# A change to a kernel

A Trainium2 kernel in raw Bass. Each change is traced through the code before it is run; then its result is given, and at the end why.

## The inputs

From the reference program:

~~~python
D_MODEL = 1024
BATCH = 1
SEQ = 256
DEPTH = 2
DEC_BATCH = 1
DEC_SEQ = 512
PAST_LEN = 128
GRID_W = 64
HEAD_DIM = 64
AXIAL_DIM = HEAD_DIM // 2
GQA_HEADS = 8
GQA_KV_HEADS = 2
GQA_GROUP = GQA_HEADS // GQA_KV_HEADS
DIFF_HEADS = 4
DIFF_V_DIM = 2 * HEAD_DIM
GQA_Q = GQA_HEADS * HEAD_DIM
GQA_KV = GQA_KV_HEADS * HEAD_DIM
DIFF_QK = DIFF_HEADS * 2 * HEAD_DIM
DIFF_V = DIFF_HEADS * DIFF_V_DIM
MIX_WIDTH = GQA_Q + DIFF_V
IN_WIDTH = GQA_Q + 2 * GQA_KV + 2 * DIFF_QK + DIFF_V
SPLITS = (GQA_Q, GQA_Q + GQA_KV, GQA_Q + 2 * GQA_KV, GQA_Q + 2 * GQA_KV + DIFF_QK, GQA_Q + 2 * GQA_KV + 2 * DIFF_QK)
D_FF = ((8 * D_MODEL + 3 * 256 - 1) // (3 * 256)) * 256
ROPE_THETA = 10000.0
Q_BLOCK = 128
NORM_EPS = 1e-6
DIFF_NORM_EPS = 1e-5
kernel_name = "hybrid_gqa_axial_diffattn_encoder"
_drawn_inputs = setup_inputs
def setup_inputs(seed: int = 0) -> dict:
    key = jax.random.key(seed)
    ks = jax.random.split(key, 18)
    f32 = jnp.float32
    def gain(k, shape):
        return 1.0 + 0.02 * jax.random.normal(k, shape, f32)
    return {
        "x_prompt": jax.random.normal(ks[0], (BATCH, SEQ, D_MODEL), f32),
        "x_sample": jax.random.normal(ks[1], (DEC_BATCH, DEC_SEQ, D_MODEL), f32),
        "w_in": jax.random.normal(ks[2], (DEPTH, D_MODEL, IN_WIDTH), f32) * D_MODEL ** -0.5,
        "w_out": jax.random.normal(ks[3], (DEPTH, MIX_WIDTH, D_MODEL), f32) * MIX_WIDTH ** -0.5,
        "attn_norm": gain(ks[4], (DEPTH, D_MODEL)),
        "gqa_q_norm": gain(ks[5], (DEPTH, HEAD_DIM)),
        "gqa_k_norm": gain(ks[6], (DEPTH, HEAD_DIM)),
        "diff_lambda_q1": 0.1 * jax.random.normal(ks[7], (DEPTH, HEAD_DIM), f32),
        "diff_lambda_k1": 0.1 * jax.random.normal(ks[8], (DEPTH, HEAD_DIM), f32),
        "diff_lambda_q2": 0.1 * jax.random.normal(ks[9], (DEPTH, HEAD_DIM), f32),
        "diff_lambda_k2": 0.1 * jax.random.normal(ks[10], (DEPTH, HEAD_DIM), f32),
        "diff_sub_norm": gain(ks[11], (DEPTH, DIFF_V_DIM)),
        "ffn_norm": gain(ks[12], (DEPTH, D_MODEL)),
        "w_gate_up": jax.random.normal(ks[13], (DEPTH, D_MODEL, 2 * D_FF), f32) * D_MODEL ** -0.5,
        "w_down": jax.random.normal(ks[14], (DEPTH, D_FF, D_MODEL), f32) * D_FF ** -0.5,
        "final_norm": gain(ks[15], (D_MODEL,)),
    }
def setup_inputs(seed=0):
    import zlib
    import numpy as np
    out = dict(_drawn_inputs(seed))
    spreads = {}
    factors = {'gqa_q_norm': 8.0,
     'gqa_k_norm': 8.0,
     'diff_lambda_q2': 4.136,
     'diff_sub_norm': 3.656,
     'ffn_norm': 3.2,
     'final_norm': 2.842}
    for name, (base, spread) in spreads.items():
        noise = np.random.default_rng([zlib.crc32(name.encode()), seed]).standard_normal(out[name].shape)
        drawn = base * np.exp(spread * noise) if base else spread * noise
        out[name] = __import__('jax').numpy.asarray(drawn.astype(out[name].dtype))
    for name, factor in factors.items():
        out[name] = (out[name] * factor).astype(out[name].dtype)
    return out
~~~

## The kernel

This version passes the check below. Parts that the changes do not touch are left out, as marked.

~~~python
import concourse.bass as bass
from concourse import mybir
from contextlib import ExitStack
F32 = mybir.dt.float32
F32R = mybir.dt.float32r
BF16 = mybir.dt.bfloat16
F16 = mybir.dt.float16
ALU = mybir.AluOpType
ACT = mybir.ActivationFunctionType
AX = mybir.AxisListType
P = 128
D = 1024
KT = D // P
T_PROMPT, T_SAMPLE = 2, 4
T = T_PROMPT + T_SAMPLE
TOK = T * P
HALF_TOK = TOK // 2
# ... lines 18 to 32 left out
SPLIT_CHUNKS = CHUNKS_IN + 6
# ... lines 34 to 43 left out
GROUPS = [2, 4, 4, 4, 4, 4]
FIRST = [sum(GROUPS[:_g]) for _g in range(len(GROUPS))]
LAST_G = len(GROUPS) - 1
assert sum(GROUPS) == FT
GROUP = 4
SEVEN = [_g for _g in range(LAST_G) if GROUPS[_g] == 4]
PLAIN = [_j for _g in range(len(GROUPS)) if _g not in SEVEN for _j in range(FIRST[_g], FIRST[_g] + GROUPS[_g])]
# ... lines 51 to 53 left out
T1, T2, T3, T4 = range(4)
# ... lines 55 to 59 left out
def group_before(j):
    return FIRST.index(j) - 1 if j and j in FIRST else None
def width(g):
    return 14 if g in SEVEN else 2 * GROUPS[g]
# ... lines 64 to 88 left out
def slots(j):
    if j % 2 == 0:
        return 2, 3
    return (1, 0) if group_before(j - 1) in SEVEN else (0, 1)
# ... lines 93 to 111 left out
for _j in range(FT):
# ... lines 113 to 115 left out
    if _g in SEVEN:
# ... lines 117 to 132 left out
for _g in SEVEN:
    for _i, (_b, _t) in enumerate([(B11, None), (B11, T1), (B11, T2), (B22, None), (B12, T3), (B21, None), (B21, T4)]):
        for _k in range(2):
            _r = seven_operand(_g, _i, _k)
            SOURCE[_r] = (DOWN_BUFFER[_b], ("down", _g, _b), _k * COLS, None)
            if _t is not None:
                DOWN_MADE[_r] = 4 * SEVEN.index(_g) + _t
for _g, _n in enumerate(GROUPS):
    for _c in range(2):
        for _k in range(0 if _g in SEVEN else _n):
# ... lines 143 to 146 left out
for _r in range(down_operand(LAST_G, 0, 0)):
    _last = any(_r == down_operand(_g, _c, _n - 1) for _g, _n in enumerate(GROUPS) if _g not in SEVEN for _c in range(2))
    _seven = any(_r == seven_operand(_g, _i, 1) for _g in SEVEN for _i in range(7))
    USED_AT.append((USED_AT[-1] if USED_AT else 0) + (T if _last else 3 if _seven else 0 if _r == OUT_R - 1 else 1))
ADDED_AT = [4 * T + sum(21 if _h in SEVEN else 2 * T for _h in range(_g)) for _g in range(len(GROUPS) + 1)]
FIRST_AT = {PRODUCT_1[_j] + (2 if group_before(_j - 1) in SEVEN else 0): _j for _j in range(2, FT)}
# ... lines 153 to 170 left out
def build(nc, x_prompt, x_sample, w_in, w_out, gqa_q_norm, gqa_k_norm, lam_vectors, sub_gains, gains, w_gate_up,
          w_down, ident_c, rope_c, laminit_c, y_prompt, y_sample):
    ctx = ExitStack()
    with ctx:
# ... lines 175 to 180 left out
            def at(self, l, k):
                return l * self.per + (self.credit + 1 + k)
# ... lines 183 to 240 left out
        with ExitStack() as ffn:
# ... lines 242 to 249 left out
            with ExitStack() as sevens:
                act_raw = sb("act_raw", [P, GROUP, TOK], F32, sevens)
                act_sum = sb("act_sum", [P, 2, HALF_TOK], F32, sevens)
# ... lines 253 to 277 left out
        def act_quarter(half, second):
            return act_raw[:, 2 * second:2 * second + 2, half * HALF_TOK:(half + 1) * HALF_TOK]
        def part_source(i):
            return [act_quarter(0, 0), act_sum[:, :, :], act_quarter(0, 0), act_sum[:, :, :], act_quarter(1, 0),
                    act_quarter(0, 1), act_quarter(1, 1)][i]
# ... lines 283 to 311 left out
        w_lo_done = Signal("w_lo_done", SPLIT_CHUNKS)
# ... lines 313 to 370 left out
        down_t = Signal("down_t", 4 * len(SEVEN))
        first_sum = Signal("first_sum", len(SEVEN))
        later_sums = Signal("later_sums", 3 * len(SEVEN))
        part_hi_done = Signal("part_hi_done", 7 * len(SEVEN))
        part_lo_done = Signal("part_lo_done", 7 * len(SEVEN))
# ... lines 376 to 410 left out
        def loaded(l, s, what):
            return (l * len(LOADS[s]) + (LOADS[s].index(what) + 1)) * 16
        def down_added(g, c, t):
            return ADDED_AT[g] + c * T + down_order(c).index(t)
# ... lines 415 to 418 left out
        def tile_left(l, j):
            if j in PLAIN:
                return actT_lo_done.sem, actT_lo_done.at(l, PLAIN.index(j))
# ... lines 422 to 428 left out
        def at(i, n=1):
            return bass.ds(i, n)
# ... lines 431 to 442 left out
        def _(sp):
            load_x(sp, 0)
            sp.dma_start(ident[:, :], ident_c).then_inc(ident_loaded.sem, 16)
            def load(l, n, src, k, cols):
# ... lines 447 to 450 left out
                elif n >= RAW:
                    sp.wait_ge(w_lo_done.sem, w_lo_done.at(l, n - RAW))
                sp.dma_start(w_raw[n % RAW][:, :].rearrange("p (k c) -> p k c", k=k),
                             src.rearrange("l p k c -> (l p) k c")).then_inc(w_loaded[n % RAW].sem, 16)
            def load_tile(l, j):
                for u in range(2):
# ... lines 457 to 459 left out
                    elif j == 1:
                        sp.wait_ge(w_lo_done.sem, w_lo_done.at(l, SPLIT_CHUNKS - RAW + u))
                    elif group_before(j - 1) in SEVEN:
                        g = group_before(j - 1)
                        if u:
                            sp.wait_ge(down_t.sem, down_t.at(l, 4 * SEVEN.index(g) + T4))
# ... lines 466 to 489 left out
            def load_seven(l, g):
                f0 = FIRST[g]
                for b, kk, c in ((B22, 2, 1), (B11, 0, 0), (B12, 0, 1), (B21, 2, 0)):
                    s = DOWN_BUFFER[b]
                    if b == B22 and g == SEVEN[0]:
# ... lines 495 to 501 left out
                    else:
                        sp.wait_ge(ff_lo.sem, ff_lo.at(l, seven_operand(g, 3, 1)))
                        sp.wait_ge(down_t.sem, down_t.at(l, 4 * SEVEN.index(g) + T3))
# ... lines 505 to 507 left out
            for l in range(L):
# ... lines 509 to 512 left out
                        n += 1
                        if l == 0 and n <= RAW:
                            for t in ((3,), (4, 5))[n - 1]:
                                load_x(sp, t)
                for kk, c in ((0, 0), (2, 0), (0, 1), (2, 1), (4, 0), (6, 0), (4, 1), (6, 1)):
                    load(l, n, wout[at(l), :, kk:kk + 2, c * COLS:(c + 1) * COLS], 2, COLS)
                    n += 1
                for j in range(FT):
                    load_tile(l, j)
                    if group_before(j) in SEVEN:
                        load_seven(l, group_before(j))
                    elif group_before(j) is not None:
                        load_down(l, group_before(j))
                load_down(l, LAST_G)
            for t in range(T):
                dst = y_prompt[0, t * P:(t + 1) * P, :] if t < T_PROMPT else \
                    y_sample[0, (t - T_PROMPT) * P:(t - T_PROMPT + 1) * P, :]
                sp.wait_ge(h_ready.sem, h_ready.at(L, t))
                sp.dma_start(dst, h_row[:, t % 3, :]).then_inc(y_stored[t % 3].sem, 16)
            for s in range(3):
# ... lines 533 to 542 stand in the diff
                pool.dma_start(sub_all[:, :], sub_gains).then_inc(const_loaded.sem, 16)
                pool.dma_start(rope[:, :, :, :], rope_c).then_inc(const_loaded.sem, 16)
            pool.memset(neg_half[:, :], -0.5).then_inc(pool_consts.sem, 1)
            pool.memset(eps_col[:, :], EPS).then_inc(pool_consts.sem, 1)
            def inverse_rms(l, e, sums, sums_ready, mean, mean_ready, out, out_ready, eps):
                pool.wait_ge(sums_ready.sem, sums_ready.at(l, e))
                pool.tensor_tensor(mean, sums, eps, ALU.add).then_inc(mean_ready.sem, 1)
                pool.wait_ge(mean_ready.sem, mean_ready.at(l, e))
                pool.tensor_tensor(out, mean, neg_half[:, 0:out.shape[1]], ALU.pow).then_inc(out_ready.sem, 1)
            def row_rms(l, m, t):
                e = T + POS[t] if m else t
                c = slice(t, t + 1)
                inverse_rms(l, e, ss[:, c], ss_done, ms[:, c], ms_done, rstd[:, c], rstd_done, eps_col[:, 0:1])
# ... lines 556 to 563 stand in the diff
                pool.tensor_tensor(r2[:, 0:COLS], r2[:, COLS:D], r1[:, 0:COLS], ALU.subtract).then_inc(s34_done.sem, 1)
            def fourth_row(l, p):
                r1 = h_rows[:, p, :]
                pool.wait_ge(block_tr.sem, block_tr.at(l, EVENT[A12, p]))
                pool.tensor_tensor(r1[:, COLS:D], r1[:, COLS:D], r1[:, 0:COLS],
                                   ALU.subtract).then_inc(s34_done.sem, 1)
            def first_combinations(l, j):
                gs, us = slots(j)
                gate, up = raw_of(gs), raw_of(us)
                pool.wait_ge(ff_loaded[us].sem, loaded(l, us, ("up", j)))
                pool.wait_ge(ff_lo.sem, ff_lo.at(l, operand(j, 1)))
                pool.tensor_tensor(gate[:, 0:COLS], up[:, 0:COLS], gate[:, 0:COLS],
                                   ALU.subtract).then_inc(t_done.sem, 1)
                pool.wait_ge(t_done.sem, t_done.at(l, combination(j, 0)))
                pool.tensor_tensor(up[:, 0:COLS], up[:, COLS:2 * COLS], up[:, 0:COLS],
                                   ALU.subtract).then_inc(t_done.sem, 1)
            def second_combinations(l, j):
                gs, us = slots(j)
                gate, up = raw_of(gs), raw_of(us)
                pool.wait_ge(ff_lo.sem, ff_lo.at(l, operand(j, 5)))
                pool.tensor_tensor(gate[:, 0:COLS], up[:, COLS:2 * COLS], gate[:, 0:COLS],
                                   ALU.subtract).then_inc(t_done.sem, 1)
                pool.wait_ge(t_done.sem, t_done.at(l, combination(j, 2)))
# ... lines 587 to 606 stand in the diff
                pool.wait_ge(qk_hi_done.sem, qk_hi_done.at(l, p * 4 + (2 * part + i)))
                pool.tensor_tensor(lo[:, cols], one(qkT[:, at(b), cols]), hi[:, cols].bitcast(F32),
                                   ALU.subtract).then_inc(qk_split.sem, 1)
            def split_both(l, p, part, i, b):
                cols = PARTS[part]
                hi = (q_hi, k_hi)[i]
                pool.wait_ge(scores_done.sem, scores_done.at(l, ((p - 1) * T + (5 if part else 1)) * 2 + 1))
                pool.tensor_copy(hi[:, cols], one(qkT[:, at(b), cols])).then_inc(qk_hi_done.sem, 1)
                split_low(l, p, part, i, b)
            def chunk_low(l, n):
                pool.wait_ge(w_hi_done.sem, w_hi_done.at(l, n))
                pool.tensor_tensor(w_lo[n % SPLIT][:, :], w_raw[n % RAW][:, :], w_hi[n % SPLIT][:, :].bitcast(F32),
                                   ALU.subtract).then_inc(w_lo_done.sem, 1)
            def split_chunk(l, n):
                pool.wait_ge(w_loaded[n % RAW].sem, (l * (CHUNKS // RAW) + n // RAW + 1) * 16)
                pool.wait_ge(USED[n - SPLIT][0].sem, USED[n - SPLIT][0].at(l, USED[n - SPLIT][1]))
                pool.tensor_copy(w_hi[n % SPLIT][:, :], w_raw[n % RAW][:, :]).then_inc(w_hi_done.sem, 1)
                chunk_low(l, n)
            def head_rms(l, p, t):
                c = slice(t, t + 1)
                inverse_rms(l, (p - 4) * T + t, oss[:, c], oss_done, oms[:, c], oms_done, orstd[:, c], orstd_done,
                            eps_row[:, c])
                pool.wait_ge(orstd_done.sem, orstd_done.at(l, (p - 4) * T + t))
                pool.wait_ge(o_taken.sem, o_taken.at(l, (p - 4) * T + t))
                pool.tensor_scalar(mix[:, t, :], mix[:, t, :], orstd[:, c], None, ALU.mult).then_inc(mix_diff.sem, 1)
# ... lines 632 to 637 stand in the diff
                for g in range(2):
                    heads = PROJ[g][3]
                    for t in range(T):
                        e = g * T + t
                        b = t % 2
                        if e >= 2:
                            pool.wait_ge(scaled.sem, scaled.at(l, e - 2))
                        inverse_rms(l, e, hss[:, b, 0:heads], hss_done, hms[:, b, 0:heads], hms_done,
                                    hrstd[:, b, 0:heads], hrstd_done, eps_col[:, 0:heads])
                for part in range(2):
                    split_low(l, 0, part, 0, 0)
                    split_low(l, 0, part, 1, 8)
                for p in range(4):
                    for part in range(2):
                        split_both(l, p + 1, part, 0, p + 1)
                        split_both(l, p + 1, part, 1, 8 + (p + 1) // 2 if p < 3 else 10)
                    if p < 2:
                        split_chunk(l, CHUNKS_IN + p)
                for p in range(4, PAIRS):
                    for t in range(T):
                        head_rms(l, p, t)
                        if p == 5 and t in (3, 4):
                            chunk_low(l, CHUNKS_IN + t - 1)
                        if t in (0, 2) and p < PAIRS - 1:
                            split_low(l, p + 1, t // 2, 0, p + 1)
                            split_low(l, p + 1, t // 2, 1, p + 7)
                row_rms(l, 1, 0)
                row_rms(l, 1, 1)
                row_rms(l, 1, 3)
                third_row(l, 0)
                row_rms(l, 1, 4)
                fourth_row(l, 0)
                third_row(l, 1)
                row_rms(l, 1, 2)
                fourth_row(l, 1)
                first_combinations(l, 0)
                row_rms(l, 1, 5)
                first_combinations(l, 1)
# ... lines 676 to 685 stand in the diff
            norm(L, 0)
        @block.scalar
        def _(act):
            def high(l, n0, turn, used, event):
                act.wait_ge(w_loaded[n0 % RAW].sem, (l * (CHUNKS // RAW) + (turn + 1)) * 16)
                if used is not None:
                    act.wait_ge(used.sem, used.at(l, event))
                act.activation(w_hi[n0 % SPLIT][:, :], w_raw[n0 % RAW][:, :], ACT.Copy).then_inc(w_hi_done.sem, 1)
            def high_at(l, n):
                if n < SPLIT:
                    used, event = (last_used, n - len(LAST_USED)) if l else (None, 0)
                else:
                    used, event = USED[n - SPLIT]
                high(l, n, (n if n < CHUNKS_IN + 4 else n + 2) // RAW, used, event)
            def output_high(l, r):
                n = CHUNKS_IN + 4 + r // 2
                act.wait_ge(w_loaded[n % RAW].sem, (l * (CHUNKS // RAW) + n // RAW + 1) * 16)
                act.activation(ring_of(r)[0], w_raw[n % RAW][:, r % 2 * COLS:(r % 2 + 1) * COLS],
                               ACT.Copy).then_inc(ff_hi.sem, 1)
            def operand_high(l, r):
                s, what, off, made = SOURCE[r]
                act.wait_ge(ff_loaded[s].sem, loaded(l, s, what))
                if made is not None:
                    act.wait_ge(t_done.sem, t_done.at(l, made))
                if r in DOWN_MADE:
                    act.wait_ge(down_t.sem, down_t.at(l, DOWN_MADE[r]))
                if r < RING - 1:
                    act.wait_ge(late_used.sem, late_used.at(l, r - OUT_R))
                elif r == RING - 1:
                    act.wait_ge(out_done.sem, out_done.at(l, 2 * T - 2))
                elif r - RING == OUT_R - 1:
                    act.wait_ge(out_done.sem, out_done.at(l, 2 * T - 1))
                else:
                    act.wait_ge(ff_used.sem, ff_used.at(l, USED_AT[r - RING] - 1))
                act.activation(ring_of(r)[0], raw_of(s)[:, off:off + COLS], ACT.Copy).then_inc(ff_hi.sem, 1)
# ... lines 721 to 828 left out
            def part_high(l, g, i):
                e = SEVEN.index(g)
                if i >= 2:
                    act.wait_ge(ff_used.sem, seven_used(l, g, i - 2))
                elif e:
                    act.wait_ge(ff_used.sem, seven_used(l, g - 1, 6 - i))
                if i == 0:
                    act.wait_ge(act_ready.sem, act_ready.at(l, FIRST[g] + 1))
                elif i == 1:
                    act.wait_ge(first_sum.sem, first_sum.at(l, e))
                elif i in (2, 3, 4):
                    act.wait_ge(later_sums.sem, later_sums.at(l, 3 * e + (1, 2, 0)[i - 2]))
                act.activation(part_hi[:, i % 2, :, :], part_source(i), ACT.Copy).then_inc(part_hi_done.sem, 1)
# ... lines 842 to 937 left out
            for l in range(L):
# ... lines 939 to 979 left out
                operand_high(l, OUT_R + 13)
                operand_high(l, OUT_R + 14)
                silu_second(l, 0)
                operand_high(l, OUT_R + 15)
                act_high(l, 0)
                for j in range(2, FT - 1):
                    s = stage_start(j)
                    if j > 2:
                        keep_u2(l, j - 1)
                    operand_high(l, s + 5)
                    keep_p1(l, j)
                    operand_high(l, s + 6)
                    keep_u3(l, j - 1)
                    operand_high(l, s + 7)
                    g = group_before(j)
                    if g in SEVEN:
                        operand_high(l, s + 8)
                        part_high(l, g, 0)
                        silu_first(l, j)
# ... lines 999 to 1011 stand in the diff
                    silu_first(l, j)
                    operand_high(l, s + 8)
                    operand_high(l, s + 9)
                    silu_second(l, j - 1)
                    operand_high(l, s + 10)
                    operand_high(l, s + 11)
                    if j - 1 in PLAIN:
                        act_high(l, j - 1)
                    if group_before(j) is not None:
                        for i in range(2 * GROUPS[group_before(j)]):
                            operand_high(l, s + (12 + i))
                s = stage_start(FT - 1)
                keep_u2(l, FT - 2)
                operand_high(l, s + 5)
                keep_p1(l, FT - 1)
                operand_high(l, s + 6)
                keep_u3(l, FT - 2)
                operand_high(l, s + 7)
                operand_high(l, s + 8)
# ... lines 1031 to 1056 left out
        def _(dve):
            def low(l, n0, n):
                dve.wait_ge(w_hi_done.sem, w_hi_done.at(l, n))
                dve.tensor_tensor(w_lo[n0 % SPLIT][:, :], w_raw[n0 % RAW][:, :], w_hi[n0 % SPLIT][:, :].bitcast(F32),
                                  ALU.subtract).then_inc(w_lo_done.sem, 1)
            def normed_row(l, m, t, free, free_value):
                dve.wait_ge(rstd_done.sem, rstd_done.at(l, T + POS[t] if m else t))
                if free is not None:
                    dve.wait_ge(free.sem, free_value)
                dst = h_rows[:, t, :] if m else h_row[:, t % 3, :]
                dve.scalar_tensor_tensor(dst, x[:, t, :], rstd[:, t:t + 1], gain[:, :], ALU.mult,
                                         ALU.mult).then_inc(h_ready.sem, 1)
            def late_row(l, t):
                if l < L:
                    normed_row(l, 0, t, h_tr, h_tr.at(l, 2 * (t - 3) + 1))
                else:
                    normed_row(l, 0, t, y_stored[t % 3], 16)
            def first_combinations(l, j):
# ... lines 1075 to 1078 left out
                dve.tensor_tensor(gate[:, 0:COLS], up[:, 0:COLS], gate[:, 0:COLS],
                                   ALU.subtract).then_inc(t_done.sem, 1)
                dve.wait_ge(t_done.sem, t_done.at(l, combination(j, 0)))
                dve.tensor_tensor(up[:, 0:COLS], up[:, COLS:2 * COLS], up[:, 0:COLS],
                                   ALU.subtract).then_inc(t_done.sem, 1)
            def second_combinations(l, j):
# ... lines 1085 to 1089 left out
                dve.tensor_tensor(gate[:, 0:COLS], up[:, COLS:2 * COLS], gate[:, 0:COLS],
                                   ALU.subtract).then_inc(t_done.sem, 1)
                dve.wait_ge(t_done.sem, t_done.at(l, combination(j, 2)))
                dve.wait_ge(ff_lo.sem, ff_lo.at(l, operand(j, 2)))
                dve.tensor_tensor(gate[:, COLS:2 * COLS], gate[:, COLS:2 * COLS], gate[:, 0:COLS],
                                   ALU.subtract).then_inc(t_done.sem, 1)
            def operand_low(l, r):
                s, off = (r // 2 % RAW, r % 2 * COLS) if r < OUT_R else (SOURCE[r][0], SOURCE[r][2])
                hi, lo = ring_of(r)
                dve.wait_ge(ff_hi.sem, ff_hi.at(l, r))
                dve.tensor_tensor(lo, raw_of(s)[:, off:off + COLS], hi.bitcast(F32),
                                  ALU.subtract).then_inc(ff_lo.sem, 1)
                if r in FIRST_AT:
                    first_combinations(l, FIRST_AT[r])
                elif r in PRODUCT_5[1:]:
                    second_combinations(l, PRODUCT_5.index(r))
            def block_low(l, e):
# ... lines 1107 to 1109 left out
                dve.tensor_tensor(lo, bank[:, BLOCK_BANK[e], :].rearrange("p (k q) -> p k q", q=P), hi.bitcast(F32),
                                  ALU.subtract).then_inc(block_lo.sem, 1)
            def early_rows(l, p):
# ... lines 1113 to 1117 left out
                dve.tensor_tensor(r1[:, 0:COLS], s1_row(p), r1[:, 0:COLS], ALU.subtract).then_inc(s12_done.sem, 1)
# ... lines 1119 to 1139 left out
            def act_low(l, j):
                k = j % GROUP
                dve.wait_ge(actT_hi_done.sem, actT_hi_done.at(l, PLAIN.index(j)))
                dve.tensor_tensor(actT_lo[:, k, :], gate_pair(j), actT_hi[:, k, :].bitcast(F32),
                                  ALU.subtract).then_inc(actT_lo_done.sem, 1)
            def transposed_low(l, t):
                for b in range(2):
                    e = 2 * t + b
                    dve.wait_ge(hT_hi_done.sem, hT_hi_done.at(l, e))
                    dst = (slice(None), slice(4 * b, 4 * b + 4), slice(t * P, (t + 1) * P))
                    dve.tensor_tensor(hT_lo[dst], bank[:, BANK_T + b, :].rearrange("p (k q) -> p k q", q=P),
                                      hT_hi[dst].bitcast(F32), ALU.subtract).then_inc(hT_lo_done.sem, 1)
            def add_down(l, g, c, t):
                o = down_order(c).index(t)
                dve.wait_ge(ff_used.sem, ff_used.at(l, USED_AT[down_operand(g, c, GROUPS[g] - 1)] - T + o))
                xs = x[:, t, c * COLS:(c + 1) * COLS]
                dve.tensor_tensor(xs, xs, bank[:, DOWN_BANK[t], :], ALU.add).then_inc(x_added.sem, 1)
            def down_combination(l, g, t):
                e = 4 * SEVEN.index(g)
                if t == T1:
                    dve.wait_ge(ff_loaded[1].sem, loaded(l, 1, ("down", g, B12)))
                    dve.wait_ge(ff_lo.sem, ff_lo.at(l, seven_operand(g, 0, 1)))
                    out, a, b = 0, 1, 0
                elif t == T3:
                    dve.wait_ge(down_t.sem, down_t.at(l, e + T1))
                    out, a, b = 1, 4, 1
                elif t == T2:
                    dve.wait_ge(ff_loaded[4].sem, loaded(l, 4, ("down", g, B22)))
                    dve.wait_ge(ff_lo.sem, ff_lo.at(l, seven_operand(g, 1, 1)))
                    out, a, b = 0, 4, 0
                else:
                    dve.wait_ge(ff_lo.sem, ff_lo.at(l, seven_operand(g, 5, 1)))
                    out, a, b = 4, 4, 0
                dve.tensor_tensor(raw_of(out)[:, :], raw_of(a)[:, :], raw_of(b)[:, :],
                                   ALU.subtract).then_inc(down_t.sem, 1)
            def sum_first(l, g):
# ... lines 1176 to 1181 stand in the diff
                dve.tensor_tensor(part_lo[:, i % 2, :, :], part_source(i), hi, ALU.subtract).then_inc(part_lo_done.sem, 1)
            def add_seven(l, g, i, m):
                half, c = QUARTER[i]
                dve.wait_ge(ff_used.sem, ff_used.at(l, USED_AT[seven_operand(g, i, 1)] - 3 + m))
                if i == 3:
                    dve.wait_ge(x_added.sem, x_added.at(l, seven_added(g, 2, m)))
                xs = x[:, 3 * half + m, c * COLS:(c + 1) * COLS]
                dve.tensor_tensor(xs, xs, bank[:, (DOWN_W if i % 2 else DOWN_X)[m], :], ALU.add).then_inc(x_added.sem, 1)
            def add_last(l, u):
                dve.wait_ge(last_done.sem, last_done.at(l, u))
                c = last_halves(u // 2)[u % 2]
                xs = x[:, u // 2, c * COLS:(c + 1) * COLS]
                dve.tensor_tensor(xs, xs, bank[:, LAST_BANK[u % T], :], ALU.add).then_inc(x_added.sem, 1)
            def value_place(g, t):
                if g == G_KV:
                    return slice(0, P), bank[:, t, P:2 * P], v_rest_kv[t % 2]
                return slice(P, P + DIFF_V), bank[:, t, :], v_rest_dv[t % 2]
            def value_rest(l, g, t):
                e = t if g == G_KV else T + t
# ... lines 1201 to 1204 left out
                dve.tensor_tensor(rest, src, v[0][:, t, cols], ALU.subtract).then_inc(v_rest.sem, 1)
            def third_part(l, g, t):
# ... lines 1207 to 1209 left out
                dve.tensor_tensor(v[2][:, t, cols], rest, v[1][:, t, cols], ALU.subtract).then_inc(v2_done.sem, 1)
# ... lines 1211 to 1292 left out
            def probT_low(l, e, t, h, b, scale):
                nk = seq_of(t)[1] // P
                dve.wait_ge(pT_hi[h].sem, pT_hi[h].at(l, e))
                dve.scalar_tensor_tensor(probT[:, b, 1, 0:nk, :],
                                         bank[:, BANK_PT + b, 0:nk * P].rearrange("p (k q) -> p k q", q=P), scale,
                                         probT[:, b, 0, 0:nk, :], ALU.mult, ALU.subtract).then_inc(pT_lo[h].sem, 1)
            def mixT_low(l, p, part, gqa, e=0):
# ... lines 1300 to 1303 left out
                if gqa:
                    i = dve.tensor_tensor(dst, bank[:, mix_bank(e), 0:n * P], hi, ALU.subtract)
                else:
                    i = dve.scalar_tensor_tensor(dst, bank[:, mix_bank(e), 0:n * P], sub_gain[:, :], hi, ALU.mult,
                                                 ALU.subtract)
# ... lines 1309 to 1372 left out
            def lambdas():
                dve.wait_ge(lam_loaded.sem, 16)
                dve.wait_ge(laminit_loaded.sem, 16)
                pairs = lam_in[:, :, :, :].rearrange("p (s a) l d -> p s a (l d)", a=2)
                dve.tensor_tensor(lam_prod[:, :, :, :].rearrange("p s l d -> p s (l d)"), pairs[:, :, 0, :],
                                  pairs[:, :, 1, :], ALU.mult).then_inc(lam_step.sem, 1)
                dve.wait_ge(lam_step.sem, 1)
                dve.tensor_reduce(lam_sum[:, :, :], lam_prod[:, :, :, :], AX.X, ALU.add).then_inc(lam_step.sem, 1)
                dve.wait_ge(lam_exp_done.sem, 1)
                dve.tensor_tensor(lam_dif[:, :], lam_exp[:, 1, :], lam_exp[:, 0, :], ALU.subtract).then_inc(lam_step.sem, 1)
                dve.wait_ge(lam_step.sem, 3)
                dve.tensor_tensor(lam_dif[:, :], lam_dif[:, :], laminit[:, 0, :], ALU.subtract).then_inc(lam_step.sem, 1)
                dve.wait_ge(lam_step.sem, 4)
                dve.tensor_scalar(lam_s[:, 0, :], lam_dif[:, :], -1.0, 1.0, ALU.mult, ALU.max).then_inc(lam_step.sem, 1)
                dve.wait_ge(lam_step.sem, 5)
                dve.tensor_tensor(lam_s[:, 0, :], lam_s[:, 0, :], lam_dif[:, :], ALU.max).then_inc(lam_step.sem, 1)
                dve.wait_ge(lam_step.sem, 6)
                dve.reciprocal(lam_s[:, 1, :], lam_s[:, 0, :]).then_inc(lam_step.sem, 1)
                dve.wait_ge(lam_step.sem, 7)
            dve.sem_inc(mix_gqa.sem, 2)
# ... lines 1393 to 1411 stand in the diff
                for g, (_, _, k, _) in enumerate(PROJ):
                    for c in range(KT // k):
                        if g == G_KV and c == 0:
                            low(l, 2, 2)
                            n += 1
                            continue
                        if g and c < 3:
                            rotate(l, g - 1, 2 * c)
                            rotate(l, g - 1, 2 * c + 1)
                        if c == KT // k - 1:
                            read_projection(l, g)
                        if n + 2 < CHUNKS_IN:
                            low(l, n + 2, n + 2)
                        if g == G_KV:
                            layer_constants(l)
                        n += 1
                row_max(l, 1, 1)
                for e in range(GROUPED):
                    grouped_step(l, e)
                probT_low(l, GROUPED - 1, T - 1, 1, 1, P_SCALE)
# ... lines 1432 to 1435 left out
                low(l, SPLIT_CHUNKS - 2, SPLIT_CHUNKS - 2)
                low(l, SPLIT_CHUNKS - 1, SPLIT_CHUNKS - 1)
# ... lines 1438 to 1443 left out
                normed_row(l, 1, 0, None, None)
                add_to_x(l, 4)
                normed_row(l, 1, 1, None, None)
# ... lines 1447 to 1452 left out
                normed_row(l, 1, 3, None, None)
# ... lines 1454 to 1458 left out
                normed_row(l, 1, 4, None, None)
# ... lines 1460 to 1468 left out
                normed_row(l, 1, 2, None, None)
# ... lines 1470 to 1477 left out
                normed_row(l, 1, 5, None, None)
# ... lines 1479 to 1498 left out
                up_first(l, 0)
                gated(l, 0)
                act_low(l, 0)
                for j in range(2, FT - 1):
                    s = stage_start(j)
                    operand_low(l, s + 4)
                    operand_low(l, s + 5)
                    up_second(l, j - 1)
                    operand_low(l, s + 6)
                    g = group_before(j)
                    if g in SEVEN:
                        operand_low(l, s + 7)
                        operand_low(l, s + 8)
                        down_combination(l, g, T1)
                        gate_first(l, j)
                        part_low(l, g, 0)
                        operand_low(l, s + 9)
                        operand_low(l, s + 10)
                        down_combination(l, g, T2)
# ... lines 1518 to 1531 stand in the diff
                            operand_low(l, s + (14 + 2 * i))
                            if i == 2:
                                down_combination(l, g, T4)
                        for i in (5, 6):
                            for m in range(3):
                                add_seven(l, g, i, m)
                        continue
                    gate_first(l, j)
                    operand_low(l, s + 7)
                    operand_low(l, s + 8)
                    operand_low(l, s + 9)
                    up_first(l, j - 1)
                    gated(l, j - 1)
                    operand_low(l, s + 10)
                    if j - 1 in PLAIN:
                        act_low(l, j - 1)
                    if g is not None:
                        n = GROUPS[g]
                        for i in range(2 * n):
# ... lines 1551 to 1579 left out
                for t in range(T):
                    add_last(l, 2 * t)
                    if t == T - 1 and l + 1 < L:
                        low(l + 1, 0, 0)
                    add_last(l, 2 * t + 1)
                    if t == T - 1 and l + 1 < L:
                        low(l + 1, 1, 1)
                    if t and l + 1 < L:
                        transposed_low(l + 1, t - 1)
                    if t < 3:
                        normed_row(l + 1, 0, t, None, None)
                    else:
                        late_row(l + 1, t)
# ... lines 1593 to 1595 left out
        def _(pe):
# ... lines 1597 to 1714 left out
            def fill(l, m):
                f, half = divmod(m, 2)
                n = CHUNKS_IN + f // T * 2 + half
                if f % T == 0:
                    pe.wait_ge(w_lo_done.sem, w_lo_done.at(l, n))
# ... lines 1720 to 1752 left out
            for l in range(L):
# ... lines 1754 to 1761 left out
                if l == 0:
                    transpose_rows(l, 0)
                    for t in range(T + 2):
                        if t < T:
                            if t + 1 < T:
                                transpose_rows(l, t + 1)
                            if t == 0:
                                pe.wait_ge(w_lo_done.sem, w_lo_done.at(l, 0))
                            pe.wait_ge(hT_lo_done.sem, hT_lo_done.at(l, 2 * t + 1))
                            proj_product(G_KV, t, 0, 0)
                        if t == 2:
                            pe.wait_ge(w_lo_done.sem, w_lo_done.at(l, 1))
                        if t >= 2:
                            proj_product(G_KV, t - 2, 1, 1)
                else:
                    for t in range(T):
                        if t == 0:
                            pe.wait_ge(w_lo_done.sem, w_lo_done.at(l, 0))
# ... lines 1780 to 1782 left out
                        pe.wait_ge(x_added.sem, x_added.at(l - 1, last_added(T + LAST_BANK.index(t))))
                        proj_product(G_KV, t, 0, 0)
                    pe.wait_ge(w_lo_done.sem, w_lo_done.at(l, 1))
# ... lines 1786 to 1788 left out
                for g in range(1, len(PROJ)):
                    for c in range(4):
                        pe.wait_ge(w_lo_done.sem, w_lo_done.at(l, n))
# ... lines 1792 to 1821 left out
                def output_unit(u):
# ... lines 1823 to 1826 left out
                    for k in range(4, KT):
# ... lines 1828 to 1831 left out
                        else:
                            n = SPLIT_CHUNKS - 2 + (k - 4) // 2
                            b_hi, b_lo = [ap[:, k % 2, :] for ap in chunk(n, 2)]
                            if u == 2:
                                pe.wait_ge(w_lo_done.sem, w_lo_done.at(l, n))
# ... lines 1837 to 1890 left out
                def after_down(j, t):
                    g = group_before(j - (2 if t == 2 else 1))
                    if g in SEVEN:
# ... lines 1894 to 1945 left out
                def down(g):
                    n = GROUPS[g]
                    j = FIRST[g] + n - 1
                    for c in range(2):
                        for k in range(n):
# ... lines 1951 to 1954 left out
                            if c == 0:
                                pe.wait_ge(actT_lo_done.sem, actT_lo_done.at(l, PLAIN.index(FIRST[g] + k)))
# ... lines 1957 to 1971 left out
                def down_seven(g):
                    j = FIRST[g] + 3
                    for i in range(7):
                        pe.wait_ge(part_lo_done.sem, part_lo_done.at(l, 7 * SEVEN.index(g) + i))
                        for k in range(2):
# ... lines 1977 to 1979 left out
                            for m in range(3):
                                b = (DOWN_W if i % 2 else DOWN_X)[m]
                                if k == 0:
                                    if i >= 2:
                                        pe.wait_ge(x_added.sem, x_added.at(l, seven_added(g, i - 2, m)))
                                    elif b in (6, 7):
                                        pe.wait_ge(x_added.sem, x_added.at(
                                            l, down_added(0, 1, m) if g == SEVEN[0] else seven_added(g - 1, 6, m)))
# ... lines 1988 to 2018 left out
                def last_down(t):
# ... lines 2020 to 2022 left out
                    for i, (c, k) in enumerate(order):
# ... lines 2024 to 2028 left out
                        if first:
                            out[c] = last_unit(2 * t + last_halves(t).index(c))
                        if t == 0:
                            pe.wait_ge(ff_lo.sem, ff_lo.at(l, r))
                            pe.wait_ge(actT_lo_done.sem, actT_lo_done.at(l, PLAIN.index(FIRST[LAST_G] + k)))
# ... lines 2034 to 2055 left out
                for j in range(2, FT - 1):
# ... lines 2057 to 2063 left out
                    if group_before(j) in SEVEN:
# ... lines 2065 to 2122 left out
~~~

## The check

Each version is built for the chip and then run in the instruction-level simulator with its race detector on. The run must end, and the outputs must be finite and agree with the reference within bounds. A version can fail by a data race, a semaphore race, a deadlock, NaN or inf, wrong values, a read of memory that it has not written, or a refusal by the build. The simulator fills memory that was never written with NaN and refuses most reads of bytes that still belong to an earlier tile.

## Change 1, to the kernel above

~~~diff
--- before.py
+++ after.py
@@ -533,10 +533,11 @@
                 sp.wait_ge(y_stored[s].sem, 16 * T // 3)
         @block.gpsimd
         def _(pool):
-            def later_loads():
+            def lambda_loads():
                 pool.dma_start(lam_in[:, :, :, :].rearrange("p i l d -> p (i l d)"),
                                row(lam_vectors.rearrange("i l d -> (i l d)"))).then_inc(lam_loaded.sem, 16)
                 pool.dma_start(laminit[:, :, :], laminit_c).then_inc(laminit_loaded.sem, 16)
+            def later_loads():
                 for i, src in enumerate((gqa_q_norm, gqa_k_norm)):
                     pool.dma_start(qk_gain[:, i, :, :].rearrange("p l d -> p (l d)"),
                                    row(src.rearrange("l d -> (l d)"))).then_inc(const_loaded.sem, 16)
@@ -556,8 +557,10 @@
             def norm(l, m):
                 for t in range(T):
                     row_rms(l, m, t)
-                    if l == 0 and t == 2:
-                        later_loads()
+                    if l == 0 and t == 3:
+                        lambda_loads()
+                        pool.wait_ge(w_lo_done.sem, w_lo_done.at(l, 0))
+                        chunk_low(l, 1)
             def third_row(l, p):
                 r1, r2 = h_rows[:, p, :], h_rows[:, p + 3, :]
                 pool.wait_ge(s12_done.sem, s12_done.at(l, 2 * p + 1))
@@ -587,20 +590,6 @@
                 pool.wait_ge(ff_lo.sem, ff_lo.at(l, operand(j, 2)))
                 pool.tensor_tensor(gate[:, COLS:2 * COLS], gate[:, COLS:2 * COLS], gate[:, 0:COLS],
                                    ALU.subtract).then_inc(t_done.sem, 1)
-            def later_sum(l, g, n):
-                e = SEVEN.index(g)
-                if n == 0:
-                    pool.wait_ge(first_sum.sem, first_sum.at(l, e))
-                    out, a, b = act_quarter(1, 0), act_quarter(0, 0), act_quarter(1, 0)
-                elif n == 1:
-                    pool.wait_ge(part_lo_done.sem, part_lo_done.at(l, 7 * e))
-                    pool.wait_ge(later_sums.sem, later_sums.at(l, 3 * e))
-                    out, a, b = act_quarter(0, 0), act_sum[:, :, :], act_quarter(0, 0)
-                else:
-                    pool.wait_ge(part_lo_done.sem, part_lo_done.at(l, 7 * e + 1))
-                    pool.wait_ge(later_sums.sem, later_sums.at(l, 3 * e + 1))
-                    out, a, b = act_sum[:, :, :], act_quarter(0, 1), act_quarter(0, 0)
-                pool.tensor_tensor(out, a, b, ALU.subtract).then_inc(later_sums.sem, 1)
             def split_low(l, p, part, i, b):
                 cols = PARTS[part]
                 hi, lo = ((q_hi, q_lo), (k_hi, k_lo))[i]
@@ -632,6 +621,8 @@
             pool.wait_ge(pool_consts.sem, 2)
             for l in range(L):
                 norm(l, 0)
+                if l == 0:
+                    later_loads()
                 pool.wait_ge(h_ready.sem, h_ready.at(l, T - 1))
                 pool.dma_start(gain[:, :],
                                row(gains[at(l * 2 + 1), :].rearrange("o c -> (o c)"))).then_inc(gain_loaded.sem, 16)
@@ -676,10 +667,6 @@
                 second_combinations(l, 0)
                 third_row(l, 2)
                 fourth_row(l, 2)
-                for g in SEVEN:
-                    later_sum(l, g, 0)
-                    later_sum(l, g, 1)
-                    later_sum(l, g, 2)
                 pool.wait_ge(ff_lo.sem, ff_lo.at(l, seven_operand(SEVEN[-1], 6, 1)))
                 pool.dma_start(gain[:, :],
                                row(gains[at(l * 2 + 2), :].rearrange("o c -> (o c)"))).then_inc(gain_loaded.sem, 16)
@@ -999,13 +986,12 @@
                         operand_high(l, s + 9)
                         operand_high(l, s + 10)
                         silu_second(l, j - 1)
-                        operand_high(l, s + 11)
                         part_high(l, g, 1)
-                        for i in range(12, 15):
+                        for i in range(11, 15):
                             operand_high(l, s + i)
                         for i in range(1, 6):
+                            part_high(l, g, i + 1)
                             operand_high(l, s + (13 + 2 * i))
-                            part_high(l, g, i + 1)
                             operand_high(l, s + (14 + 2 * i))
                         operand_high(l, s + 25)
                         continue
@@ -1176,6 +1162,20 @@
                 dve.wait_ge(act_ready.sem, act_ready.at(l, FIRST[g] + 3))
                 dve.tensor_tensor(act_sum[:, :, :], act_quarter(1, 0), act_quarter(1, 1),
                                   ALU.add).then_inc(first_sum.sem, 1)
+            def later_sum(l, g, n):
+                e = SEVEN.index(g)
+                if n == 0:
+                    dve.wait_ge(first_sum.sem, first_sum.at(l, e))
+                    out, a, b = act_quarter(1, 0), act_quarter(0, 0), act_quarter(1, 0)
+                elif n == 1:
+                    dve.wait_ge(part_lo_done.sem, part_lo_done.at(l, 7 * e))
+                    dve.wait_ge(later_sums.sem, later_sums.at(l, 3 * e))
+                    out, a, b = act_quarter(0, 0), act_sum[:, :, :], act_quarter(0, 0)
+                else:
+                    dve.wait_ge(part_lo_done.sem, part_lo_done.at(l, 7 * e + 1))
+                    dve.wait_ge(later_sums.sem, later_sums.at(l, 3 * e + 1))
+                    out, a, b = act_sum[:, :, :], act_quarter(0, 1), act_quarter(0, 0)
+                dve.tensor_tensor(out, a, b, ALU.subtract).then_inc(later_sums.sem, 1)
             def part_low(l, g, i):
                 hi = part_hi[:, i % 2, :, :].bitcast(F32)
                 dve.wait_ge(part_hi_done.sem, part_hi_done.at(l, 7 * SEVEN.index(g) + i))
@@ -1393,19 +1393,17 @@
             dve.sem_inc(o_taken.sem, 1)
             dve.sem_inc(mixT_lo_done.sem, 1)
             dve.wait_ge(first_gain_loaded.sem, 16)
-            for t in range(3):
+            for t in range(2):
                 normed_row(0, 0, t, None, None)
             for l in range(L):
                 if l == 0:
                     transposed_low(l, 0)
                     low(l, 0, 0)
-                    late_row(l, 3)
-                    transposed_low(l, 1)
-                    late_row(l, 4)
-                    low(l, 1, 1)
-                    transposed_low(l, 2)
-                    late_row(l, 5)
-                    for t in range(3, T):
+                    normed_row(l, 0, 2, None, None)
+                    for t in range(1, 4):
+                        transposed_low(l, t)
+                        late_row(l, t + 2)
+                    for t in range(4, T):
                         transposed_low(l, t)
                     lambdas()
                 n = 0
@@ -1518,14 +1516,17 @@
                         up_first(l, j - 1)
                         gated(l, j - 1)
                         sum_first(l, g)
-                        operand_low(l, s + 11)
+                        later_sum(l, g, 0)
                         part_low(l, g, 1)
-                        down_combination(l, g, T3)
-                        for i in range(12, 15):
+                        later_sum(l, g, 1)
+                        later_sum(l, g, 2)
+                        for i in range(11, 15):
                             operand_low(l, s + i)
                         for i in range(1, 6):
                             add_seven(l, g, i - 1, 0)
                             part_low(l, g, i + 1)
+                            if i == 1:
+                                down_combination(l, g, T3)
                             add_seven(l, g, i - 1, 1)
                             operand_low(l, s + (13 + 2 * i))
                             add_seven(l, g, i - 1, 2)
~~~

### Trace

1. The hunks, in order.
   - Pool loads: `later_loads` loses `lam_in` and `laminit`, which go to `lambda_loads`.
   - `norm`: at l=0, t=3, Pool runs `lambda_loads`, waits for `w_lo_done` and does `chunk_low(l, 1)` (`w_raw`, `w_hi`, `w_lo`).
   - Pool's `later_sum` is removed.
   - `later_loads` now follows `norm(0, 0)`.
   - The Pool loop over SEVEN is removed.
   - ACT: `part_high(1)` moves before `operand_high(s+11)`, and `part_high(i+1)` before the pair s+13+2i, s+14+2i.
   - DVE gains `later_sum` (`act_raw`, `act_sum`, `later_sums`).
   - DVE's layer-0 start: row 2 is written later, and `low(l, 1, 1)` disappears.
   - DVE's seven stage: the sums are inserted, s+11 follows them, and T3 moves behind `part_low(2)`.

2. Is lambda data still loaded before use? `lambdas()` opens with `wait_ge(lam_loaded.sem, 16)` and `wait_ge(laminit_loaded.sem, 16)`. Each semaphore still has its one DMA of 16. The loads into `qk_gain`, `sub_all` and `rope` keep their `const_loaded` increments and are only issued later. Their waiting lines are left out. Pool's norm rows use none of them, so nothing printed makes rows 0 to 5 depend on those loads.

3. Does chunk 1 still get its low part exactly once in layer 0? Pool's `chunk_low(0, 1)` waits for `w_hi_done.at(0, 1)`, subtracts and increments `w_lo_done`. DVE's `low(l, 1, 1)` is gone from the l=0 branch. In layer 1, `low(l + 1, 1, 1)` stands and the Pool branch is off. The operands are all in SBUF, which Pool may read and write, and Pool already used this helper for later chunks.

4. Can mixed increments of `w_lo_done` meet the wrong wait? The events are DVE chunk 0, Pool chunk 1, DVE chunk 2. Pool waits for `w_lo_done.at(l, 0)` first, so chunk 1 cannot count as chunk 0. DVE's `low(l, 2, 2)` stands after `transposed_low(0, 4)`, which needs row 4 transposed. PE transposes row 4 at t=3, after its `wait_ge(w_lo_done.sem, w_lo_done.at(l, 0 + 1))` at t=2. Chunk 2's increment therefore follows Pool's on every schedule. SP's refill of chunk 1's raw buffer waits for the n-RAW event, which likewise includes Pool's read.

5. Does the new start deadlock? The unrolled DVE order is rows 0, 1; low h 0; `low(0)`; row 2; low h 1; row 3; low h 2; row 4; low h 3; row 5; low h 4, 5.
   - `low(0)` needs no Pool work past row 1.
   - Pool stops after rstd 3 until `low(0)` and w_hi 1 complete, then makes rstd 4.
   - Row 3 needs rstd 3 and h_tr of row 0. Both are available.
   - Low h 2 needs row 2 transposed at PE t=1. That needs chunk 0 and row 0's h, then row 2, already written.
   - Row 4 needs rstd 4, hence ACT's high of chunk 1.
   ACT's layer start is left out. The old DVE order ran `low(l, 1, 1)` before `transposed_low(l, 2)`. PE reached row 4's transpose only after chunk 1's low, so that high could not sit behind row 4's transposed output. If it sits behind row 3's, row 3 is already written by then. No cycle shows in printed lines.

6. Are the `h_row` slots safe? Rows 3, 4, 5 reuse slots 0, 1, 2. `late_row` waits for `h_tr.at(l, 2 * (t - 3) + 1)`, events 1, 3, 5, the second transposes of rows 0, 1, 2. `h_ready` still increments in the order 0 to 5. That closes the reuse.

7. Do the sums keep their data order on DVE? For e=0:
   - n=0 waits for `first_sum`, then rewrites quarter (1,0), whose read by `sum_first` has completed.
   - n=1 waits for part_lo event 0 and later_sums event 0. Part 0 has then been read by ACT and DVE, so quarter (0,0) may be rewritten.
   - n=2 waits for part_lo event 1 and later_sums event 1. Part 1 read `act_sum`, so `act_sum` may be rewritten, and the new (0,0) is visible.
   ACT's parts 2, 3, 4 wait for later_sums events 1, 2, 0, which matches. The next group has base 3e and base 7e (3 and 7), and all three increments come from one engine. The Trainium skill warns that DVE's DRAIN does not make a same-engine read-after-write safe ("VectorE: DVE Perf Modes"). Explicit waits stand between each dependent pair here.

8. Can DVE stall on its own sums? n=1 needs `part_low(0)`, issued earlier. n=2 needs `part_low(1)`, issued between n=0 and n=1. `part_low(1)` needs ACT's `part_high(1)`, which now precedes s+11 and waits only for `first_sum` and, for e>0, the previous group's part 5. Had ACT kept s+11 first there would be no circle either, as a high does not need the low of its own index.

9. Where do the down operands lie? T1 waits for seven operand (0,1) after low s+8, T2 for (1,1) after s+10, T4 for (5,1) after s+18. This fits s+7+2i+k: part 4 is s+15, s+16, and part 6 is s+19, s+20. Does the later T3 starve an operand? Only part 4 has T3 in `DOWN_MADE`. DVE lows s+11 to s+14, then `add_seven(0, 0)`, `part_low(2)`, T3, then low s+15. ACT highs s+11 to s+14, then `part_high(2)`, then high s+15, which waits for T3. Because `part_high(2)` stands ahead of s+15, `part_low(2)` can finish and T3 follows. Leaving the old ACT order would have closed a cycle, and the hunk avoids it.

10. Does the earlier `part_high(i+1)` wait for something behind it? It needs PE's part i-1, whose operands end at s+6+2i. At i=1 that is s+8, at i=3 s+12, at i=5 s+16, while ACT has already issued through s+12+2i. PE's part 2 needs `add_seven(0, m)`, which DVE issues in trip 1, and part 6 needs `add_seven(4, m)` in trip 5. The trips advance.

11. T3's buffers: it reads raw 4 and raw 1 and writes raw 1. T2 earlier waited for B22 in raw 4. SP reloads raw 4 with B21 only after `down_t` T3 and operand (3,1), that is s+14. The load needed at s+17 follows both. The `down_t` order stays T1, T2, T3, T4.

12. Does removing Pool's loop expose the `gain` reload? Pool still waits for `ff_lo` of the last seven operand, which DVE issues after the layer's `normed_row(l, 1, ...)` reads.

13. No fault was found. The riskiest new access is Pool's increment of `w_lo_done` between two DVE increments, closed by PE's chunk-1 wait before row 4's transpose. The remaining risk is the unprinted ACT start and `const_loaded` waits. The forecast is a pass.

Verdict before the run: it passes the check (chance of passing: 88 in 100).

### Result

The version passed the check.

## Why change 1 passed

A near version deadlocked:

~~~text
DeadlockException: Deadlock detected!
simulate(): machine quiescent with 17 timeline(s) still parked — deadlock:
  core 0 I-14270: parked on SemWait { wait: SyncWait { sync_type: semaphore, id: 185, ant_name: Some("part_lo_done"), wait_mode: sem_ge_imm, wait_value: Some(3), wait_reg: None }, receive_overhead_ns: 12 }
  core 0 I-147: parked on SemWait { wait: SyncWait { sync_type: semaphore, id: 181, ant_name: Some("down_t"), wait_mode: sem_ge_imm, wait_value: Some(3), wait_reg: None }, receive_overhead_ns: 0 }
[cut]
~~~

From that version to this one:

~~~diff
--- before.py
+++ after.py
@@ -991,6 +991,6 @@
                             operand_high(l, s + i)
                         for i in range(1, 6):
+                            part_high(l, g, i + 1)
                             operand_high(l, s + (13 + 2 * i))
-                            part_high(l, g, i + 1)
                             operand_high(l, s + (14 + 2 * i))
                         operand_high(l, s + 25)
~~~

The place most easily broken is the seven-product stage. DVE now runs `part_low(l, g, i + 1)` and, at `i == 1`, `down_combination(l, g, T3)` after it. Part 2 therefore comes before T3 on DVE.

On ACT, `operand_high(s + 15)` feeds part 4, the only part marked T3, and waits on `down_t` for `DOWN_MADE[r]`. The line that keeps the order right is `part_high(l, g, i + 1)`, issued before `operand_high(l, s + (13 + 2 * i))`. High part 2 then depends on nothing behind T3, so `part_low` can finish and T3 follows.

The near version had those two ACT lines the other way round. ACT waited at s+15 for T3. T3 stood behind DVE's `part_low` of part 2, and that needed `part_hi_done` from the ACT instruction behind s+15.

The message fits. `part_lo_done` at 3 is PE's wait for part 2 of the first group in layer 0, and `down_t` at 3 is T3. ACT's operand and SP's B21 load both use that value, so which of them I-147 is remains open. DVE's wait is likely among the entries cut.

The kernel before the change issued T3 before `part_low` of part 2, which made the old ACT order harmless. The rule is the code's own: each queue stops at an unmet wait, and the waits closed a cycle.

The trace in hindsight. The forecast was right. Step 9 decided it: it placed part 4 at s+15 and s+16, put `part_high(2)` ahead of s+15, and said that the old ACT order "would have closed a cycle". The near version's deadlock bears this out. Step 13 named Pool's `w_lo_done` increment as the riskiest access, while the neighbouring failure lay in step 9's place.

Step 5 rested on ACT's unprinted layer start, step 2 on unprinted `const_loaded` waits, and step 11 inferred from unprinted lines which branch and buffer B21 takes. The pass settles all three for the simulator. Nothing was run on a chip.

To carry over. When a combination on one engine moves behind a low part, check that the other engine issues the matching high part before the first operand that waits for that combination.
